# A change to a kernel

A Trainium2 kernel in Tile. Each change is traced through the code before it is run; then its result is given, and at the end why.

## The inputs

From the reference program:

~~~python
D_MODEL = 2048
BATCH = 1
SEQ = 256
DEPTH = 1
CHUNK = 64
N_MEM = 256
HG_WIDTH = D_MODEL // 2
HG_KDIM = 128
HG_HEADS = HG_WIDTH // HG_KDIM
HG_VDIM = HG_WIDTH // HG_HEADS
LRU_WIDTH = D_MODEL // 2
LRU_BLOCKS = 8
LRU_BLOCK = LRU_WIDTH // LRU_BLOCKS
CONV_WIDTH = 4
LRU_C = 8.0
XA_HEADS = 4
XA_HEAD_DIM = D_MODEL // XA_HEADS
D_FF = 256 * ((8 * D_MODEL // 3 + 255) // 256)
N_BRANCH = 2
IN_COLS = 4 * HG_WIDTH + 2 * LRU_WIDTH + N_BRANCH * D_MODEL
EPS = 1e-6
kernel_name = 'hybrid_hgrn2_rglru_gated_merge_macaron'
~~~

The reference program's inputs, by name, type and shape:

~~~text
x: float32 [1, 256, 2048]
mem: float32 [1, 256, 2048]
ffn1_norm: float32 [1, 2048]
ffn1_w_up: float32 [1, 2048, 11264]
ffn1_w_down: float32 [1, 5632, 2048]
mix_norm: float32 [1, 2048]
w_in: float32 [1, 2048, 10240]
b_gate: float32 [1, 2, 2048]
hgrn_lb_logits: float32 [2, 1024]
hgrn_norm: float32 [1, 1024]
conv_w: float32 [1, 4, 1024]
conv_b: float32 [1, 1024]
lru_wa: float32 [1, 8, 128, 128]
lru_ba: float32 [1, 1024]
lru_wx: float32 [1, 8, 128, 128]
lru_bx: float32 [1, 1024]
lru_lambda: float32 [1, 1024]
w_branch_a: float32 [1, 1024, 2048]
w_branch_b: float32 [1, 1024, 2048]
w_out: float32 [1, 2048, 2048]
xattn_norm: float32 [1, 2048]
mem_norm: float32 [1, 2048]
xattn_wq: float32 [1, 2048, 2048]
xattn_wkv: float32 [1, 2048, 4096]
xattn_wo: float32 [1, 2048, 2048]
ffn2_norm: float32 [1, 2048]
ffn2_w_up: float32 [1, 2048, 11264]
ffn2_w_down: float32 [1, 5632, 2048]
final_norm: float32 [2048]
~~~

## The kernel

This version passes the check below. Parts that the changes do not touch are left out, as marked.

~~~python
from contextlib import ExitStack, contextmanager
from itertools import count
import concourse.bass as bass
import concourse.tile as tile
from concourse import mybir
from concourse._compat import with_exitstack
F32 = mybir.dt.float32
F32R = mybir.dt.float32r
ACT = mybir.ActivationFunctionType
ALU = mybir.AluOpType
P = 128
T = 256
D = 2048
KT = D // P
DFF = 5632
FT = DFF // P
NG = DFF // 512
EPS = 1e-6
HEADS = 4
HD = D // HEADS
LEVELS = [1, 2, 4, 8, 16, 32, 64]
BACC = {"dynamic_dma_scratch_size": 1024}
VEC = {}
# ... lines 24 to 32 left out
NVEC = _at
PAD = 16
FIRST = [
# ... lines 36 to 47 left out
KINDS = {"p": "plain", "m": "mixed", "M": "mixed", "f": "fast", "a": "fast"}
def first(g):
    return [(KINDS[e[0]], g, int(e[1])) for e in FIRST[g].split()]
def ffn_order(every=False):
    out = [("mixed" if p > 5 else "fast", 0, p) for p in range(8)] if every else first(0)
    down = [("down", 0, 1, c, 0) for c in range(4)]
# ... lines 54 to 62 left out
    return out + [("down", NG - 2, 2, c, b) for c in range(4) for b in (NG - 2, NG - 1)]
def adds(name, e):
    return name == "ffn1" and e[0] == "fast" and f"a{e[2]}" in FIRST[e[1]]
def sums_ready(name, e):
    made = () if e[1] < 3 else (0, 5, 7) if e[1] % 2 else (0, 3, 5, 7)
    return name == "ffn2" and e[0] == "fast" and e[2] not in made
@with_exitstack
def block_kernel(ctx: ExitStack, tc: tile.TileContext, xT, xin, memT, vec, gfin, bgate, lruw, wu1, wd1, win, wv,
                 wg, wab, wout, wq, wk, wvm, wo, wu2, wd2, out_):
    nc = tc.nc
    pe, dve, act, sp = nc.tensor, nc.vector, nc.scalar, nc.sync
    def pool(name, bufs, **kw):
        return ctx.enter_context(tc.tile_pool(name=name, bufs=bufs, **kw))
    const = pool("const", 1)
# ... lines 77 to 80 left out
    small = pool("small", 2)
    psum = pool("psum", 8, space=bass.MemoryType.PSUM)
    kept = pool("kept", 1, space=bass.MemoryType.DRAM)
    scoped = {}
    @contextmanager
    def scope(**pools):
        with ExitStack() as inner:
            for name, bufs in pools.items():
                scoped[name] = inner.enter_context(tc.tile_pool(name=name, bufs=bufs, reuse_waits="tile"))
            yield
            for name in pools:
                del scoped[name]
    def slot(dt=F32, name="slot"):
        return slots.tile([P, 1024], dt, name=name, tag="slot")
    def t1(name="t1"):
        return scoped["tmp"].tile([P, T], F32, name=name, tag="t1")
    def bank(name="acc"):
        return psum.tile([P, 512], F32, name=name, tag="acc")
    vt = const.tile([P, NVEC], F32, name="vt")
    small_n = VEC["ident"][0]
    act.dma_start(vt[:, :small_n], vec[:, :small_n])
    def col(name, i=0, n=1):
        a = VEC[name][0] + i
        return vt[:, a:a + n]
    ones = const.tile([P, P], F32, name="ones")
    dve.memset(ones, 1.0)
    warm = bank("warm")
    for _ in range(16):
        pe.matmul(warm[:, :P], ones, ones, start=True, stop=True)
    eps = const.tile([P, 1], F32, name="eps")
    act.activation(eps, ones[:, :1], ACT.Copy, scale=EPS)
    xt = [const.tile([P, 4 * T], F32, name=f"x{q}") for q in range(4)]
    x = [xt[k // 4][:, (k % 4) * T:(k % 4 + 1) * T] for k in range(KT)]
    ident = col("ident", 0, P)
    done = {}
    def split(h, l, raw):
        done["high"] = act.activation(h, raw, ACT.Copy).ins
        done["low"] = dve.tensor_tensor(out=l, in0=raw, in1=h.bitcast(F32), op=ALU.subtract).ins
    def split_tiles():
        return hp.tile([P, 2048], F32R, name="h", tag="h"), lp.tile([P, 2048], F32R, name="l", tag="l")
    plan, ahead, made_ahead = [], [], []
    orders = {"ffn1": ffn_order(), "ffn2": ffn_order(every=True)}
    def plan_ffn(name, wu, wd):
        for e in orders[name]:
# ... lines 125 to 130 left out
            if sums_ready(name, e):
                kind = "ready"
                t = kept.tile([P, 2048], F32, name=f"t{e[1]}_{e[2]}")
# ... lines 134 to 136 left out
    def plan_columns(name, w, which):
        plan.extend(((name, i), w[i], "plain") for i in which)
    def plan_rows(name, w, g):
        plan.extend(((name, g, kq), w[g, kq], "plain") for kq in range(w.shape[1]))
    plan_ffn("ffn1", wu1, wd1)
    first_middle = len(plan)
    for hf in range(2):
# ... lines 144 to 147 left out
    for hf in range(2):
# ... lines 149 to 160 left out
    head, rest = [], {}
    def make_ahead(src, to):
        t = scoped["prep"].tile([P, 2048], F32, name="prep", tag="prep")
        nc.gpsimd.dma_start(t, src)
        yield
        b = [t[:, i * 512:(i + 1) * 512] for i in range(4)]
        with tc.issue_after(done["low"]):
            for o, x, y in ((1, 0, 1), (0, 0, 2), (2, 2, 1), (3, 3, 2)):
                dve.tensor_tensor(out=b[o], in0=b[x], in1=b[y], op=ALU.subtract)
        nc.gpsimd.dma_start(to, t)
        yield
    under_way = []
    def beside(i):
        if under_way and (i >= under_way[0][0] or "prep" not in scoped):
            next(under_way.pop(0)[1])
        if made_ahead and "prep" in scoped and i >= turn[0] and i < first_second - 4:
            turn[0] = i + (3 + len(made_ahead) % 2 if "scores" in scoped else 3 if len(made_ahead) % 3 else 2)
            steps = make_ahead(*made_ahead.pop(0))
            next(steps)
            under_way.append((i + (2 if "scores" in scoped else 3), steps))
# ... lines 181 to 204 left out
    def raw_tile():
        if "raw2" in scoped and next(loads) % 5 > 2:
            return scoped["raw2"].tile([P, 2048], F32, name="raw2", tag="raw2")
        if "raw1" in scoped and next(loads) % 4 == 3:
            return scoped["raw1"].tile([P, 2048], F32, name="raw1", tag="raw1")
        return rawp.tile([P, 2048], F32, name="raw", tag="raw")
    def begin_added(src):
        raw = raw_tile()
        l = lp.tile([P, 2048], F32R, name="l", tag="l")
        sp.dma_start(raw, src)
        act.activation(l, raw, ACT.Copy, scale=-1.0)
        nc.gpsimd.dma_start(l, src, accum_op=ALU.add)
        return raw, l
    def prepare(src, kind, cuts=1):
        if kind == "added":
            raw, l = begun.pop(0)
            h = hp.tile([P, 2048], F32R, name="h", tag="h")
            done["high"] = act.activation(h, raw, ACT.Copy).ins
            return h, l
        raw = raw_tile()
        n = 2048 // cuts
        if kind == "plain":
            h, l = split_tiles()
            for a in range(0, 2048, n):
                sp.dma_start(raw[:, a:a + n], src[:, a:a + n])
                split(h[:, a:a + n], l[:, a:a + n], raw[:, a:a + n])
            return h, l
        if kind == "ready":
            src, t = src
            sp.dma_start(raw[:, 512:], src[:, 512:])
            td = raw_tile()
            sp.dma_start(td, t)
        else:
            sp.dma_start(raw, src)
            if "raw2" in scoped:
                td = raw_tile()
            else:
                td = scoped["wide"].tile([P, 2048], F32, name="td", tag="wide")
# ... lines 243 to 254 left out
        th = hp.tile([P, 2048], F32R, name="h", tag="h")
        if "wide" in scoped:
            tl = scoped["wide"].tile([P, 2048], F32R, name="tl", tag="wide")
        else:
            tl = lp.tile([P, 2048], F32R, name="tl", tag="l")
# ... lines 260 to 262 left out
    def product(xs, *ws, late=()):
        accs = [bank() for _ in ws]
        def part(acc, w, ks):
            h, l = w
            for k in ks:
                pe.matmul(acc, h[:, k * P:(k + 1) * P], xs[k], start=k == 0, stop=False)
            flush(late)
            for k in ks:
                done["product"] = pe.matmul(acc[:, :T], l[:, k * P:(k + 1) * P], xs[k][:, :T], start=False,
                                            stop=k == KT - 1).ins
# ... lines 273 to 276 left out
        return accs
    def two_ahead(xs, name, i, at, late=()):
        if i == at:
            both = product(xs, weights(name, i), weights(name, i + 1), late=late)
            two_ahead.next = both[1]
            return both[0]
        return two_ahead.next if i == at + 1 else product(xs, weights(name, i))[0]
    def rows_product(accs, xs, w, k0, first, last):
        terms = [(xs[k0 + j], t, j) for j in range(4) for t in range(2)]
        h, l = ([v[:, j * 512:(j + 1) * 512] for j in range(4)] for v in w)
        for x, t, j in terms:
            pe.matmul(accs[t], x[:, t * P:][:, :P], h[j], start=first and j == 0, stop=False)
            pe.matmul(accs[t], x[:, T + t * P:][:, :P], h[j], start=False, stop=False)
        for x, t, j in terms:
            done["product"] = pe.matmul(accs[t], x[:, t * P:][:, :P], l[j], start=False, stop=last and j == 3).ins
    def flush(late):
        while late:
            late.pop(0)()
    def summed(acc, out=None, by=None):
        lo = t1("lo")
        act.activation(lo, acc[:, T:], ACT.Copy)
        out = t1("sum") if out is None else out
        dve.tensor_tensor(out=out, in0=acc[:, :T], in1=lo, op=ALU.add)
        if by is not None:
            dve.tensor_tensor(out=out, in0=out, in1=by, op=ALU.mult)
        return out
    class Operands:
        def __init__(self):
            self.tiles = []
            self.cur = None
        def new(self):
            if len(self.tiles) % 2 == 0:
                self.cur = slot(F32R, "ops")
            t = self.cur[:, (len(self.tiles) % 2) * 512:][:, :512]
            self.tiles.append(t)
            return t
        def add(self, src, gain=None):
            t = self.new()
            if gain is None:
                act.activation(t[:, :T], src, ACT.Copy)
                dve.tensor_tensor(out=t[:, T:], in0=src, in1=t[:, :T].bitcast(F32), op=ALU.subtract)
            else:
                act.activation(t[:, :T], src, ACT.Copy, scale=gain)
                dve.scalar_tensor_tensor(out=t[:, T:], in0=src, scalar=gain, in1=t[:, :T].bitcast(F32),
                                         op0=ALU.mult, op1=ALU.subtract)
            return t
        def add_two(self, acc):
            a = self.new()
            self.new()
            ov = self.cur.rearrange("p (z s c) -> p z s c", z=2, s=2)
            av = acc.rearrange("p (z c) -> p z c", z=2)
            act.activation(ov[:, :, 0], av, ACT.Copy)
            dve.tensor_tensor(out=ov[:, :, 1], in0=av, in1=ov[:, :, 0].bitcast(F32), op=ALU.subtract)
    class Squares:
        def __init__(self):
            self.ss = None
        def add(self, src):
            if self.ss is None:
                self.ss = scoped["norms"].tile([P, T], F32, name="ss", tag="ss", bufs=1)
                act.activation(self.ss, src, ACT.Square)
            else:
                s = t1("sq")
                act.activation(s, src, ACT.Square)
                dve.tensor_tensor(out=self.ss, in0=self.ss, in1=s, op=ALU.add)
        def rstd(self):
            acc = bank()
            pe.matmul(acc[:, :T], ones, self.ss, start=True, stop=True)
            std = t1("std")
            act.activation(std, acc[:, :T], ACT.Sqrt, bias=eps, scale=1.0 / D)
            r = scoped["norms"].tile([P, T], F32, name="rstd", tag="rstd")
            dve.reciprocal(out=r, in_=std)
            return r
        def rstd_tokens(self):
            acc = bank()
            for t in range(2):
                pe.matmul(acc[:, t:t + 1], self.ss[:, t * P:(t + 1) * P], ones[:, :1], start=True, stop=True)
            std = small.tile([P, 2], F32, name="stdt", tag="stdt")
            act.activation(std, acc[:, :2], ACT.Sqrt, bias=eps, scale=1.0 / D)
            r = small.tile([P, 2], F32, name="rtok", tag="rtok")
            dve.reciprocal(out=r, in_=std)
            return r
    FFN1_POOLS = dict(wide=3, hd=1, xd=2, raw1=1)
    FFN2_POOLS = dict(wide=2, raw2=2, hid=1, hd=1)
    class TokenSquares:
        def __init__(self):
            self.ss = small.tile([P, 8 + PAD], F32, name="sst", tag="sst")[:, :8]
        def add(self, c, ts=range(2)):
            for t in ts:
                name = "hd" if "hd" in scoped else "tmp2"
                junk = scoped[name].tile([P, 512], F32, name="junk", tag=name)
                act.activation(junk, xt[c][:, t * 512:(t + 1) * 512], ACT.Square,
                               accum_out=self.ss[:, t * 4 + c:t * 4 + c + 1])
        def rstd_tokens(self, ts=range(2)):
            std = small.tile([P, 2], F32, name="stdt", tag="stdt")
            r = small.tile([P, 2], F32, name="rtok", tag="rtok")
            a, n = ts[0], len(ts)
            s, q = std[:, a:a + n], r[:, a:a + n]
            dve.tensor_reduce(out=s, in_=self.ss[:, 4 * a:4 * (a + n)].rearrange("p (t c) -> p t c", t=n),
                              axis=mybir.AxisListType.X, op=ALU.add)
            act.activation(s, s, ACT.Sqrt, bias=eps, scale=1.0 / D)
            dve.reciprocal(out=q, in_=s)
            return r
    def root_ready(x):
        root = small.tile([P, 1], F32, name="root", tag="root")
        act.activation(root, x[:, :1], ACT.Abs)
        act.activation(root, root, ACT.Sqrt)
    def by_feature(r):
        diag = t1("diag")
        for t in range(2):
            dve.tensor_scalar(out=diag[:, t * P:(t + 1) * P], in0=ident, scalar1=r[:, t:t + 1], scalar2=None,
                              op0=ALU.mult)
        acc = bank()
        pe.matmul(acc[:, :T], ones, diag, start=True, stop=True)
        o = scoped["norms"].tile([P, T], F32, name="rstd", tag="rstd")
        act.activation(o, acc[:, :T], ACT.Copy)
        return o
    def turned(tile, which=range(2)):
        accs = [bank() for _ in which]
        for y, acc in zip(which, accs):
            for z in range(2):
                for t in range(2):
                    pe.transpose(acc[:, z * T + t * P:][:, :P], tile[:, t * 512 + (2 * y + z) * P:][:, :P], ident)
        return accs
    def normed(ops, c, gain):
        accs = turned(xt[c])
        for m in range(4):
            ops.add(accs[m // 2][:, m % 2 * T:][:, :T], col(gain, 4 * c + m))
    BOTH = [0, 2, 4, 6]
    xd = []
    def operand_pairs(src, gain, q, xg, out, every=False):
        for a in src:
            i = len(out)
            g = xg[:, i * 512:(i + 1) * 512]
            for z in range(2):
                act.activation(g[:, z * T:][:, :T], a[:, z * T:(z + 1) * T], ACT.Copy,
                               scale=col(gain, 4 * q + 2 * i + z))
            h, l = slot(F32R, "xh"), slot(F32R, "xl")
            split(h[:, :512], l[:, :512], g)
            less = None if i else (h[:, 512:768], l[:, 512:768])
            if every:
                less = None
                if q == 3:
                    if not i:
                        xd.append(slot(F32R, "xd"))
                    less = [xd[-1][:, a:a + 256] for a in (512 * i, 512 * i + 256)]
            elif 2 * q + i in BOTH:
                n = 512 * (BOTH.index(2 * q + i) % 2)
                if not n:
                    xd.append(scoped["xd"].tile([P, 1024], F32R, name="xd", tag="xd"))
                less = [xd[-1][:, a:a + 256] for a in (n, n + 256)]
            out.append(((h, l), less))
        def sums(which=((0, "less"), (0, "sums"), (1, "less"), (1, "sums"))):
            s = slot(name="xs")
            for i, ((h, l), less) in enumerate(out):
                a = [xg[:, i * 512 + j * P:][:, :P] for j in range(4)]
                def made(h, l, n, at, terms):
                    o = [s[:, at + j * P:][:, :P] for j in range(n)]
                    for j, (x, y, op) in enumerate(terms(o)):
                        dve.tensor_tensor(out=o[j], in0=x, in1=y, op=op)
                    split(h, l, s[:, at:at + n * P])
                if less and (i, "less") in which:
                    made(*less, 2, 0, lambda o: ((a[0], a[1], ALU.subtract), (a[2], a[3], ALU.subtract)))
                if (every or i or 2 * q in BOTH) and (i, "sums") in which:
                    if not every and not i and len(which) > 1:
                        s = slot(name="xs")
                    made(h[:, 512:], l[:, 512:], 4, 512 * i,
                         lambda o: ((a[1], a[3], ALU.add), (o[0], a[0], ALU.subtract),
                                    (a[1], a[0], ALU.subtract), (a[2], o[1], ALU.subtract)))
        return sums
    held = []
    def three(products, last=0, hold=False):
        for acc, (ah, al), (bh, bl), start, _ in products:
            pe.matmul(acc, ah, bh, start=start, stop=False)
            pe.matmul(acc, al, bh, start=False, stop=False)
        for acc, (ah, al), (bh, bl), _, stop in held + products[last:] + ([] if hold else products[:last]):
            pe.matmul(acc, ah, bl, start=False, stop=stop)
        held[:] = products[:last] if hold else []
    def part(pair, i, n):
        return [v[:, i * n:(i + 1) * n] for v in pair]
    PRODUCTS = {
# ... lines 457 to 461 left out
    def ffn(name, pairs, sq, then, begin=(), sums=()):
# ... lines 463 to 471 left out
        def activate(sg, gate, up, t):
            act.activation(sg, gate, ACT.Silu, scale=rstd[:, t:t + 1])
            dve.scalar_tensor_tensor(out=sg, in0=up, scalar=rstd[:, t:t + 1], in1=sg, op0=ALU.mult, op1=ALU.mult)
        def turn(g, hid):
            for y in range(2):
                acc = bank()
                for z in range(2):
                    for t in range(2):
                        pe.transpose(acc[:, z * T + t * P:][:, :P], hid[t][:, (2 * y + z) * P:][:, :P], ident)
                o = slot(F32R, "hidop")
                ov = o.rearrange("p (z s c) -> p z s c", z=2, s=2)
                av = acc.rearrange("p (z c) -> p z c", z=2)
                act.activation(ov[:, :, 0], av, ACT.Copy)
                dve.tensor_tensor(out=ov[:, :, 1], in0=av, in1=ov[:, :, 0].bitcast(F32), op=ALU.subtract)
                hids[2 * g + y] = o
        def tick():
            for i in range(len(late)):
                n, f = late.pop(0)
                if n > 1:
                    late.append((n - 1, f))
                else:
                    f()
        for at, e in enumerate(order):
# ... lines 495 to 497 left out
            if kind != "down":
# ... lines 499 to 501 left out
                for i, (a, b, n) in enumerate(PRODUCTS["ready" if sums_ready(name, e) else kind]):
# ... lines 503 to 505 left out
                    own, less = pairs[p]
                    products.append((accs[n], part(own, a, P) if a >= 0 else part(less, -1 - a, P), part(w[b // 4] if fast else w, b % 4, 512),
                                     u[0] == (p, i), u[-1] == (p, i)))
                three(products, 3 if adds(name, e) else 0, adds(name, e) and p == 6)
                last = at + 1 == len(order) or order[at + 1][1] != g or following == "down"
                ends = kind != "plain" and uses[g, 0][-1][0] == p
                if ends or last:
                    if ends or kind == "plain":
                        if "hid" in scoped:
                            ev = [scoped[n].tile([P, 1024], F32, name=n, tag=n) for n in ("hid", "hd")]
                            e0, e3, e1, e2 = (v[:, i:i + 512] for v in ev for i in (0, 512))
                        else:
                            ev = scoped["wide"].tile([P, 2048], F32, name="ev", tag="wide")
# ... lines 519 to 538 left out
            else:
# ... lines 540 to 542 left out
                for t in range(2):
# ... lines 544 to 549 left out
                    if block == first + n - 1:
                        o = xt[c][:, t * 512:(t + 1) * 512]
                        done["residual"] = dve.scalar_tensor_tensor(out=o, in0=accs["down"][t], scalar=0.5, in1=o,
                                                                    op0=ALU.mult, op1=ALU.add).ins
                        if block == NG - 1:
                            then(c, t)
            if sums:
                sums.pop(0)()
            if begin:
                begin.pop(0)()
            tick()
    pairs1, sq1 = [], TokenSquares()
    xq, sums1 = {}, []
    def head_x(p):
        q = p // 2
        if p % 2 == 0:
            xq[q] = slot(name="xf"), slot(name="xg"), []
        src, xg, out = xq[q]
        a = p % 2 * 512
        sp.dma_start(src[:, a:a + 512], xT[:, p * 512:(p + 1) * 512])
        sums = operand_pairs([src[:, a:a + 512]], "ffn1_norm", q, xg, out)
        if p % 2:
            sums1.append(sums)
        pairs1.append(out[-1])
    def head_residual(i):
        for c in (2 * i, 2 * i + 1):
            for t in range(2):
                sp.dma_start(xt[c][:, t * 512:(t + 1) * 512], xin[t * P:(t + 1) * P, c * 512:(c + 1) * 512])
            sq1.add(c)
        if i:
            sp.dma_start(vt[:, small_n:NVEC], vec[:, small_n:])
    head += [lambda p=p: head_x(p) for p in range(8)]
    for i in range(2):
        rest[4 + i] = lambda i=i: head_residual(i)
    for q, i in enumerate((3, 7, 8, 9)):
        rest[i] = lambda q=q: sums1[q](((0, "less"), (1, "sums")))
    def late_sums(q):
        with tc.issue_after(done["low"]):
            sums1[q](((0, "sums"),))
    for q, i in ((1, 16), (2, 17), (3, 26)):
        rest[i] = lambda q=q: late_sums(q)
    def first_sums():
        (h, l), _ = pairs1[0]
        s = slot(name="xs")
        a, o = ([s[:, n + j * P:][:, :P] for j in range(4)] for n in (0, 512))
        with tc.issue_after(done["low"]):
            dve.tensor_tensor(out=s[:, :512], in0=h[:, :512].bitcast(F32), in1=l[:, :512].bitcast(F32), op=ALU.add)
            for j, (x, y, op) in enumerate(((a[1], a[3], ALU.add), (o[0], a[0], ALU.subtract),
                                            (a[1], a[0], ALU.subtract), (a[2], o[1], ALU.subtract))):
                dve.tensor_tensor(out=o[j], in0=x, in1=y, op=op)
            split(h[:, 512:], l[:, 512:], s[:, 512:])
    rest[33] = first_sums
    par = const.tile([P, 96], F32, name="par")
    lb, oml, c8, nc8 = (par[:, i * 8:(i + 1) * 8] for i in range(4))
    w = [par[:, 32 + i * 8:40 + i * 8] for i in range(8)]
    def parameters():
        l0, l1, lam = col("lb0", 0, 8), col("lb1", 0, 8), col("lam", 0, 8)
        dve.tensor_tensor(out=w[0], in0=l0, in1=l1, op=ALU.max)
        dve.tensor_tensor(out=w[1], in0=l0, in1=w[0], op=ALU.subtract)
        dve.tensor_tensor(out=w[2], in0=l1, in1=w[0], op=ALU.subtract)
        act.activation(w[1], w[1], ACT.Exp)
        act.activation(w[2], w[2], ACT.Exp)
        dve.tensor_tensor(out=w[2], in0=w[1], in1=w[2], op=ALU.add)
        dve.reciprocal(out=w[2], in_=w[2])
        dve.tensor_tensor(out=lb, in0=w[1], in1=w[2], op=ALU.mult)
        dve.tensor_scalar(out=oml, in0=lb, scalar1=-1.0, scalar2=1.0, op0=ALU.mult, op1=ALU.add)
        act.activation(w[3], lam, ACT.Abs)
        act.activation(w[3], w[3], ACT.Exp, scale=-1.0)
        dve.tensor_scalar(out=w[4], in0=w[3], scalar1=2.0, scalar2=None, op0=ALU.add)
        dve.reciprocal(out=w[4], in_=w[4])
        dve.tensor_tensor(out=w[4], in0=w[3], in1=w[4], op=ALU.mult)
        dve.tensor_tensor(out=w[5], in0=w[4], in1=w[4], op=ALU.mult)
        dve.tensor_scalar(out=w[6], in0=w[5], scalar1=1.0 / 19, scalar2=None, op0=ALU.mult)
        for k in range(8, 0, -1):
            dve.scalar_tensor_tensor(out=w[6], in0=w[6], scalar=1.0 / (2 * k + 1), in1=w[5],
# ... lines 625 to 648 left out
    middle.enter_context(scope(tmp=6, tmp2=1, norms=2))
# ... lines 650 to 653 left out
    def pump(n):
        while n > 0 and side:
            try:
                with tc.issue_after(done["product"]):
                    n -= n if next(side[0]) else 1
            except StopIteration:
                side.pop(0)
    def heads(t):
        return t.rearrange("p (h t) -> p h t", h=4)
    Q, F, G, XB, GB = ({} for _ in range(5))
    v = [scoped["extra"].tile([P, 1024], F32, name=f"v{t}", tag="extra") for t in range(2)]
    rs = {}
    def proj(i):
        acc = two_ahead(xs, "in", i, 8, late2)
        if not rs:
            rs["t"] = sq2.rstd_tokens()
            rs["f"] = by_feature(rs["t"])
        return acc
    def unit_silu(to, base, i):
        hf, h = divmod(i, 4)
        if h == 0:
            to[hf] = slot(name="silu")
        s = summed(proj(base + i), by=rs["f"])
        o = heads(to[hf])[:, h]
        act.activation(o, s, ACT.Sigmoid)
        dve.tensor_tensor(out=o, in0=o, in1=s, op=ALU.mult)
    def unit_f(i):
        hf, h = divmod(i, 4)
        if h == 0:
            F[hf] = slot(name="f")
        s = summed(proj(8 + i), by=rs["f"])
        o = heads(F[hf])[:, h]
        act.activation(s, s, ACT.Sigmoid)
        dve.tensor_scalar(out=o, in0=s, scalar1=oml[:, i:i + 1], scalar2=lb[:, i:i + 1], op0=ALU.mult, op1=ALU.add)
    def unit_plain(to, base, i):
        hf, h = divmod(i, 4)
        if h == 0:
            to[hf] = slot(name="plain")
        summed(proj(base + i), out=heads(to[hf])[:, h], by=rs["f"])
    vacc = {}
    def unit_v(g, kq):
        if kq == 0:
            vacc[g] = [bank(), bank()]
        rows_product(vacc[g], xs, weights("v", g, kq), 4 * kq, kq == 0, kq == 3)
        if kq == 3:
            for t in range(2):
                act.activation(v[t][:, g * 512:(g + 1) * 512], vacc[g][t], ACT.Copy, scale=rs["t"][:, t:t + 1])
# ... lines 701 to 715 left out
    Y = {}
    S = scoped["scores"].tile([P, 3 * 512], F32, name="S", tag="S")
    dve.memset(S[:, :1024], 0.0)
    def hgrn(hf):
# ... lines 720 to 745 left out
        tot, at = f, 0
# ... lines 747 to 781 left out
        acc = bank()
# ... lines 783 to 787 left out
        for pair in range(2):
            os, squares = [], []
            for z in range(2):
                h = pair * 2 + z
                c = (hf * 4 + h) * P
                o = bank()
                pe.matmul(o[:, :T], v[0][:, c:c + P], Sv[:, ::2, h, :], start=True, stop=False)
                pe.matmul(o[:, P:T], v[1][:, c:c + P], Sv[:, 1, h, :], start=False, stop=True)
                os.append(o)
                s = t1("osq")
                act.activation(s, o[:, :T], ACT.Square)
                squares.append(s)
            yield True
            ss = bank()
            for z in range(2):
                pe.matmul(ss[:, z * T:(z + 1) * T], ones, squares[z], start=True, stop=True)
            std = scoped["tmp2"].tile([P, 512], F32, name="ostd", tag="part")
            act.activation(std, ss, ACT.Sqrt, bias=eps, scale=1.0 / P)
            yield
            for z in range(2):
                h = pair * 2 + z
                o = heads(y)[:, h]
                r = std[:, z * T:(z + 1) * T]
                dve.reciprocal(out=r, in_=r)
# ... lines 812 to 815 left out
    def room():
        while under_way:
            next(under_way.pop(0)[1])
        parts.close()
        parts.enter_context(scope(prep=3))
        return
        yield
    def lru(hf):
        xb = heads(XB[hf])
        xc, r, i, a = slot(name="xc"), slot(name="r"), slot(name="i"), slot(name="a")
        lw = slot(name="lw")
        sp.dma_start(lw, lruw[:, hf * 1024:(hf + 1) * 1024])
        for n in range(4):
# ... lines 829 to 834 left out
            yield
        yield True
        for to, wi, bias in ((r, 0, "ba"), (i, 4, "bx")):
            for n in range(4):
                if n % 2 == 0:
                    acc = bank()
                o = acc[:, n % 2 * T:][:, :T]
                pe.matmul(o, lw[:, (wi + n) * P:(wi + n + 1) * P], heads(xc)[:, n], start=True, stop=True)
                act.activation(heads(to)[:, n], o, ACT.Sigmoid, bias=col(bias, hf * 4 + n))
        for n in range(4):
            b = hf * 4 + n
            act.activation(heads(a)[:, n], heads(r)[:, n], ACT.Exp, scale=c8[:, b:b + 1])
            act.activation(heads(r)[:, n], heads(r)[:, n], ACT.Tanh, scale=nc8[:, b:b + 1])
        m = slot(name="m")
        act.activation(m, a, ACT.Square)
        dve.scalar_tensor_tensor(out=m, in0=m, scalar=1.0, in1=r, op0=ALU.add, op1=ALU.mult)
# ... lines 851 to 866 left out
    for hf in range(2):
# ... lines 868 to 873 left out
    for hf in range(2):
# ... lines 875 to 882 left out
    def branch_a():
        for h in range(8):
            ys.add(heads(Y["a", h // 4])[:, h % 4])
            yield
# ... lines 887 to 894 left out
    def merge(c, accs):
        m = slot(name="merge")
        for t in range(2):
            o = m[:, t * 512:(t + 1) * 512]
            g = [gates[2 * c + b][:, t * 512:(t + 1) * 512] for b in range(2)]
            dve.tensor_tensor(out=o, in0=accs[0][t], in1=g[0], op=ALU.mult)
            dve.tensor_tensor(out=g[1], in0=accs[1][t], in1=g[1], op=ALU.mult)
            dve.tensor_tensor(out=o, in0=o, in1=g[1], op=ALU.add)
        def turn():
            for acc in turned(m):
                merged.add_two(acc)
        late.append(turn)
# ... lines 907 to 915 left out
    def to_residual(c, accs):
        for t in range(2):
            o = xt[c][:, t * 512:(t + 1) * 512]
            dve.tensor_tensor(out=o, in0=accs[t], in1=o, op=ALU.add)
# ... lines 920 to 929 left out
        late.append(lambda c=c: normed(xs3, c, "xattn_norm"))
# ... lines 931 to 933 left out
        acc = two_ahead(xs3.tiles, "q", m, 0, late)
# ... lines 935 to 947 left out
        acc = two_ahead(ms.tiles, "k", m, 0)
# ... lines 949 to 952 left out
    def scores(h):
        p = slot(name="p")
        pv = p.rearrange("p (t m) -> p t m", t=4)
        for t in range(2):
# ... lines 957 to 963 left out
            st = small.tile([P, 4], F32, name="st", tag="st", bufs=4)
# ... lines 965 to 971 left out
        acc = bank()
# ... lines 973 to 984 left out
    for g in range(4):
# ... lines 986 to 989 left out
        for t in range(2):
            s = slot(F32R, "vs")
            f = scoped["tmp2"].tile([P, 512], F32, name="vf", tag="part")
# ... lines 993 to 998 left out
    for h in range(HEADS):
        for j in range(4):
            acc = bank()
            for t in range(2):
                ps = probs[h][:, t * 512:(t + 1) * 512]
                s = vs[h, t]
                pe.matmul(acc, s[:, j * P:(j + 1) * P], ps, start=(t == 0), stop=False)
                pe.matmul(acc[:, :T], s[:, 512 + j * P:512 + (j + 1) * P], ps[:, :T], start=False, stop=(t == 1))
            os.add(summed(acc))
    pairs2, sums2, sq4 = [], [], TokenSquares()
    def to_ffn(c):
        out = []
        sums2.append(operand_pairs(turned(xt[c]), "ffn2_norm", c, slot(name="xg"), out, every=True))
        pairs2.extend(out)
        if c < 2:
            sums2.pop(0)()
    out3 = []
    def to_ffn_half(y):
        if not y:
            out3.append(slot(name="xg"))
            out3.append([])
        sums = operand_pairs(turned(xt[3], [y]), "ffn2_norm", 3, *out3, every=True)
        pairs2.append(out3[1][-1])
        if y:
            sums2.extend(lambda n=n: sums(((0, n), (1, n))) for n in ("less", "sums"))
    for c in range(4):
        accs = [bank(), bank()]
# ... lines 1026 to 1029 left out
        sq4.add(c)
        late += [lambda c=c: to_ffn(c)] if c < 3 else [lambda y=y: to_ffn_half(y) for y in range(2)]
    middle.close()
    assert not made_ahead and not under_way
    sq5 = TokenSquares()
    gains = []
    def to_out(c, t):
        if c % 2 == t == 0:
            gains.append(slot(name="gfin"))
            sp.dma_start(gains[-1], gfin[:, c * 512:c * 512 + 1024])
        g = gains[c // 2][:, c % 2 * 512:][:, :512]
        sq5.add(c, [t])
        y = [xt[i][:, t * 512:(t + 1) * 512] for i in range(4)]
        if c < 3:
            dve.tensor_tensor(out=y[c], in0=y[c], in1=g, op=ALU.mult)
        if c == 2 and t:
            root_ready(y[c])
        if c == 3:
            r = sq5.rstd_tokens([t])[:, t:t + 1]
            dve.scalar_tensor_tensor(out=y[3], in0=y[3], scalar=r, in1=g, op0=ALU.mult, op1=ALU.mult)
            act.activation(y[0], y[0], ACT.Copy, scale=r)
            dve.tensor_scalar(out=y[2], in0=y[2], scalar1=r, scalar2=None, op0=ALU.mult)
            act.activation(y[1], y[1], ACT.Copy, scale=r)
            for i, q in ((3, sp), (0, act), (2, sp), (1, act)):
                q.dma_start(out_[t * P:(t + 1) * P, i * 512:(i + 1) * 512], y[i])
    with scope(**FFN2_POOLS):
        ffn("ffn2", pairs2, sq4, to_out, late, sums2)
def _layout(inputs):
    import numpy as np
    a = {k: np.asarray(v) for k, v in inputs.items()}
    def columns(w):
        k, m = w.shape
        return np.ascontiguousarray(w.reshape(k // P, P, m // P, P).transpose(2, 1, 0, 3)).reshape(m // P, P, k)
    def rows(w):
        m = w.shape[1]
        w = w.reshape(-1, 4, P, m // 512, 512).transpose(3, 0, 2, 1, 4)
        return np.ascontiguousarray(w).reshape(m // 512, -1, P, 2048)
    def up(w):
        w = w.reshape(8, 2, P, 2, NG, 512)[:, :, :, ::-1]
        return np.ascontiguousarray(w.transpose(4, 0, 2, 1, 3, 5)).reshape(NG, 8, P, 2048)
    def down(w):
        w = w.reshape(NG, 4, P, 4, 512)
        return np.ascontiguousarray(w.transpose(0, 3, 2, 1, 4)).reshape(NG, 4, P, 2048)
    def by_turns(u, v):
        return np.ascontiguousarray(np.stack([t.reshape(-1, 4, 512) for t in (u, v)], axis=2)).reshape(-1, 2 * D)
    def features(t):
        return np.ascontiguousarray(t[0].T.reshape(KT, P, T).transpose(1, 0, 2)).reshape(P, KT * T)
    def vector(t):
        return t.reshape(-1, P).T
    vec = np.zeros((P, NVEC), np.float32)
    def put(name, t):
        at, n = VEC[name]
        vec[:, at:at + n] = t
    for name in ("ffn1_norm", "mix_norm", "xattn_norm", "mem_norm", "ffn2_norm", "hgrn_norm", "conv_w", "conv_b"):
        put(name, vector(a[name][0]))
    put("lb0", vector(a["hgrn_lb_logits"][0]))
    put("lb1", vector(a["hgrn_lb_logits"][1]))
    put("ba", vector(a["lru_ba"][0]))
    put("bx", vector(a["lru_bx"][0]))
    put("lam", vector(a["lru_lambda"][0]))
    put("ident", np.eye(P, dtype=np.float32))
    s, t = np.arange(P)[:, None] % 32, np.arange(32)[None, :]
    masks = [s == t] + [s // n == 2 * (t[:, :16] // n) for n in LEVELS[:5]]
    put("masks", np.concatenate(masks, axis=1).astype(np.float32))
    w = a["w_in"][0]
    win = columns(np.concatenate([w[:, :2048], w[:, 3072:6144]], axis=1))
    wg = rows(by_turns(w[:, 6144:8192], w[:, 8192:]))
    bgate = by_turns(*(np.broadcast_to(b, (P, D)) for b in a["b_gate"][0]))
    lruw = np.stack([a["lru_wa"][0].reshape(2, 4, P, P), a["lru_wx"][0].reshape(2, 4, P, P)], axis=1)
    lruw = lruw.transpose(3, 0, 1, 2, 4)
    wab = rows(by_turns(a["w_branch_a"][0], a["w_branch_b"][0]))
    wkv = a["xattn_wkv"][0]
    return {
        "xT": features(a["x"]), "xin": np.ascontiguousarray(a["x"][0]), "memT": features(a["mem"]), "vec": vec,
        "gfin": np.ascontiguousarray(np.broadcast_to(a["final_norm"], (P, D))),
        "bgate": bgate,
        "lruw": np.ascontiguousarray(lruw).reshape(P, 16 * P),
        "wu1": up(a["ffn1_w_up"][0]), "wd1": down(a["ffn1_w_down"][0]),
        "win": win, "wv": rows(w[:, 2048:3072]), "wg": wg, "wab": wab, "wout": rows(a["w_out"][0]),
        "wq": columns(a["xattn_wq"][0]), "wk": columns(wkv[:, :D]), "wvm": rows(wkv[:, D:]),
        "wo": rows(a["xattn_wo"][0]),
        "wu2": up(a["ffn2_w_up"][0]), "wd2": down(a["ffn2_w_down"][0]),
    }
def kernel(**inputs):
# ... lines 1114 to 1118 left out
    args = [
        nc.dram_tensor(n, t.shape, mybir.dt.from_np(t.dtype), kind="ExternalInput").ap() for n, t in arrays.items()
    ]
    args.append(nc.dram_tensor("out", (T, D), F32, kind="ExternalOutput").ap())
# ... lines 1123 to 1126 left out
def unlayout(o):
    return o.reshape(1, T, D)
~~~

## The check

Each version is built for the chip and then run in the instruction-level simulator with its race detector on. The run must end, and the outputs must be finite and agree with the reference within bounds. A version can fail by a data race, a semaphore race, a deadlock, NaN or inf, wrong values, a read of memory that it has not written, or a refusal by the build. The simulator fills memory that was never written with NaN and refuses most reads of bytes that still belong to an earlier tile. Tile gives a tile its slot at its first write; tiles of one tag take their slots in the order in which the code first writes them, while other ready work may be reordered; a deadlock over slots is found when the kernel is built. The race detector takes semaphore waits and drains, with what follows from them, as order. Queue order serves between TensorE's matmuls and transposes, except in the row-tile case below; on another engine it does not order a compute instruction's write after an earlier compute instruction's read, whatever the distance. It also counts as data races, when nothing orders them, two engines on one PSUM bank and 32-partition quadrant, reads included; two matmuls from different row tiles of one tiling mode into one bank and quadrant; and two Pool instructions in which different Q7 cores both read or both write the same 16 partitions, the cores being counted from each operand's start partition. A wait on an engine's compute instruction covers its earlier compute instructions. Most reads of SBUF or PSUM bytes last written under another tensor's name are refused, padding included.

## Change 1, to the kernel above

~~~diff
--- before.py
+++ after.py
@@ -98,17 +98,18 @@
         return psum.tile([P, 512], F32, name=name, tag="acc")
     vt = const.tile([P, NVEC], F32, name="vt")
     small_n = VEC["ident"][0]
-    act.dma_start(vt[:, :small_n], vec[:, :small_n])
     def col(name, i=0, n=1):
         a = VEC[name][0] + i
         return vt[:, a:a + n]
     ones = const.tile([P, P], F32, name="ones")
     dve.memset(ones, 1.0)
     warm = bank("warm")
-    for _ in range(16):
+    for _ in range(9):
         pe.matmul(warm[:, :P], ones, ones, start=True, stop=True)
     eps = const.tile([P, 1], F32, name="eps")
     act.activation(eps, ones[:, :1], ACT.Copy, scale=EPS)
+    ones_r = const.tile([P, P], F32R, name="onesr")
+    act.activation(ones_r, ones, ACT.Copy)
     xt = [const.tile([P, 4 * T], F32, name=f"x{q}") for q in range(4)]
     x = [xt[k // 4][:, (k % 4) * T:(k % 4 + 1) * T] for k in range(KT)]
     ident = col("ident", 0, P)
@@ -227,7 +228,16 @@
             h, l = split_tiles()
             for a in range(0, 2048, n):
                 sp.dma_start(raw[:, a:a + n], src[:, a:a + n])
-                split(h[:, a:a + n], l[:, a:a + n], raw[:, a:a + n])
+                if opening and not pairs1[0][1] and not a and cuts > 1 and len(pairs1) == 1:
+                    dve.tensor_scalar(out=h[:, :n], in0=raw[:, :n], scalar1=1.0, scalar2=None, op0=ALU.mult)
+                    for z in range(2):
+                        v = [t[:, z * T:(z + 1) * T] for t in opening]
+                        dve.scalar_tensor_tensor(out=v[2], in0=v[0], scalar=gain1(z), in1=v[1].bitcast(F32),
+                                                 op0=ALU.mult, op1=ALU.subtract)
+                    done["low"] = dve.tensor_tensor(out=l[:, :n], in0=raw[:, :n], in1=h[:, :n].bitcast(F32),
+                                                    op=ALU.subtract).ins
+                else:
+                    split(h[:, a:a + n], l[:, a:a + n], raw[:, a:a + n])
             return h, l
         if kind == "ready":
             src, t = src
@@ -403,15 +413,18 @@
             ops.add(accs[m // 2][:, m % 2 * T:][:, :T], col(gain, 4 * c + m))
     BOTH = [0, 2, 4, 6]
     xd = []
-    def operand_pairs(src, gain, q, xg, out, every=False):
+    def operand_pairs(src, gain, q, xg, out, every=False, made=None):
         for a in src:
             i = len(out)
             g = xg[:, i * 512:(i + 1) * 512]
             for z in range(2):
                 act.activation(g[:, z * T:][:, :T], a[:, z * T:(z + 1) * T], ACT.Copy,
-                               scale=col(gain, 4 * q + 2 * i + z))
-            h, l = slot(F32R, "xh"), slot(F32R, "xl")
-            split(h[:, :512], l[:, :512], g)
+                               scale=gain(4 * q + 2 * i + z))
+            if made:
+                h, l = made
+            else:
+                h, l = slot(F32R, "xh"), slot(F32R, "xl")
+                split(h[:, :512], l[:, :512], g)
             less = None if i else (h[:, 512:768], l[:, 512:768])
             if every:
                 less = None
@@ -444,10 +457,12 @@
                                     (a[1], a[0], ALU.subtract), (a[2], o[1], ALU.subtract)))
         return sums
     held = []
-    def three(products, last=0, hold=False):
-        for acc, (ah, al), (bh, bl), start, _ in products:
-            pe.matmul(acc, ah, bh, start=start, stop=False)
-            pe.matmul(acc, al, bh, start=False, stop=False)
+    def three(products, last=0, hold=False, apart=0):
+        high = [(acc, ah, bh, start) for acc, (ah, al), (bh, bl), start, _ in products]
+        low = [(acc, al, bh, False) for acc, (ah, al), (bh, bl), _, _ in products]
+        for i in range(len(high) + apart):
+            for acc, a, b, start in high[i:i + 1] + (low[i - apart:i - apart + 1] if i >= apart else []):
+                pe.matmul(acc, a, b, start=start, stop=False)
         for acc, (ah, al), (bh, bl), _, stop in held + products[last:] + ([] if hold else products[:last]):
             pe.matmul(acc, ah, bl, start=False, stop=stop)
         held[:] = products[:last] if hold else []
@@ -506,7 +521,8 @@
                     own, less = pairs[p]
                     products.append((accs[n], part(own, a, P) if a >= 0 else part(less, -1 - a, P), part(w[b // 4] if fast else w, b % 4, 512),
                                      u[0] == (p, i), u[-1] == (p, i)))
-                three(products, 3 if adds(name, e) else 0, adds(name, e) and p == 6)
+                three(products, 3 if adds(name, e) else 0, adds(name, e) and p == 6,
+                      2 if at == 0 and name == "ffn1" else 0)
                 last = at + 1 == len(order) or order[at + 1][1] != g or following == "down"
                 ends = kind != "plain" and uses[g, 0][-1][0] == p
                 if ends or last:
@@ -559,15 +575,31 @@
                 begin.pop(0)()
             tick()
     pairs1, sq1 = [], TokenSquares()
-    xq, sums1 = {}, []
+    xq, sums1, opening = {}, [], []
+    def gain1(k):
+        return opening[0][:, 512 + k:513 + k]
     def head_x(p):
         q = p // 2
         if p % 2 == 0:
             xq[q] = slot(name="xf"), slot(name="xg"), []
         src, xg, out = xq[q]
         a = p % 2 * 512
-        sp.dma_start(src[:, a:a + 512], xT[:, p * 512:(p + 1) * 512])
-        sums = operand_pairs([src[:, a:a + 512]], "ffn1_norm", q, xg, out)
+        if p == 0:
+            opening.append(slot(name="xf")[:, :528])
+            sp.dma_start(opening[0], xT[:, :528])
+            opening.extend((slot(F32R, "xh"), slot(F32R, "xl")))
+            for z in range(2):
+                act.activation(opening[1][:, z * T:][:, :T], opening[0][:, z * T:][:, :T], ACT.Copy, scale=gain1(z))
+            sums = None
+            pairs1.append(((opening[1], opening[2]), None))
+            return
+        sp.dma_start(src[:, a:a + 512], xT[:, 16 + p * 512:16 + (p + 1) * 512])
+        if p == 1:
+            operand_pairs([opening[0][:, :512]], gain1, 0, xg, out, made=opening[1:])
+            pairs1[0] = out[-1]
+        if p == 6:
+            sp.dma_start(vt[:, :small_n], vec[:, :small_n])
+        sums = operand_pairs([src[:, a:a + 512]], gain1, q, xg, out)
         if p % 2:
             sums1.append(sums)
         pairs1.append(out[-1])
@@ -579,8 +611,8 @@
         if i:
             sp.dma_start(vt[:, small_n:NVEC], vec[:, small_n:])
     head += [lambda p=p: head_x(p) for p in range(8)]
-    for i in range(2):
-        rest[4 + i] = lambda i=i: head_residual(i)
+    for i, at in enumerate((5, 7)):
+        rest[at] = lambda i=i: head_residual(i)
     for q, i in enumerate((3, 7, 8, 9)):
         rest[i] = lambda q=q: sums1[q](((0, "less"), (1, "sums")))
     def late_sums(q):
@@ -608,13 +640,14 @@
         dve.tensor_tensor(out=w[1], in0=l0, in1=w[0], op=ALU.subtract)
         dve.tensor_tensor(out=w[2], in0=l1, in1=w[0], op=ALU.subtract)
         act.activation(w[1], w[1], ACT.Exp)
-        act.activation(w[2], w[2], ACT.Exp)
+        last = act.activation(w[2], w[2], ACT.Exp).ins
         dve.tensor_tensor(out=w[2], in0=w[1], in1=w[2], op=ALU.add)
         dve.reciprocal(out=w[2], in_=w[2])
         dve.tensor_tensor(out=lb, in0=w[1], in1=w[2], op=ALU.mult)
         dve.tensor_scalar(out=oml, in0=lb, scalar1=-1.0, scalar2=1.0, op0=ALU.mult, op1=ALU.add)
-        act.activation(w[3], lam, ACT.Abs)
-        act.activation(w[3], w[3], ACT.Exp, scale=-1.0)
+        with tc.issue_after(last):
+            act.activation(w[3], lam, ACT.Abs)
+            act.activation(w[3], w[3], ACT.Exp, scale=-1.0)
         dve.tensor_scalar(out=w[4], in0=w[3], scalar1=2.0, scalar2=None, op0=ALU.add)
         dve.reciprocal(out=w[4], in_=w[4])
         dve.tensor_tensor(out=w[4], in0=w[3], in1=w[4], op=ALU.mult)
@@ -794,13 +827,17 @@
                 pe.matmul(o[:, :T], v[0][:, c:c + P], Sv[:, ::2, h, :], start=True, stop=False)
                 pe.matmul(o[:, P:T], v[1][:, c:c + P], Sv[:, 1, h, :], start=False, stop=True)
                 os.append(o)
-                s = t1("osq")
+                s, h = t1("osq"), scoped["tmp"].tile([P, T], F32R, name="osqh", tag="t1")
                 act.activation(s, o[:, :T], ACT.Square)
-                squares.append(s)
+                act.activation(h, s, ACT.Copy)
+                l = scoped["tmp"].tile([P, T], F32R, name="osql", tag="t1")
+                dve.tensor_tensor(out=l, in0=s, in1=h.bitcast(F32), op=ALU.subtract)
+                squares.append((h, l))
             yield True
             ss = bank()
             for z in range(2):
-                pe.matmul(ss[:, z * T:(z + 1) * T], ones, squares[z], start=True, stop=True)
+                for i, s in enumerate(squares[z]):
+                    pe.matmul(ss[:, z * T:(z + 1) * T], ones_r, s, start=i == 0, stop=i == 1)
             std = scoped["tmp2"].tile([P, 512], F32, name="ostd", tag="part")
             act.activation(std, ss, ACT.Sqrt, bias=eps, scale=1.0 / P)
             yield
@@ -838,9 +875,11 @@
             for n in range(4):
                 if n % 2 == 0:
                     acc = bank()
-                o = acc[:, n % 2 * T:][:, :T]
-                pe.matmul(o, lw[:, (wi + n) * P:(wi + n + 1) * P], heads(xc)[:, n], start=True, stop=True)
-                act.activation(heads(to)[:, n], o, ACT.Sigmoid, bias=col(bias, hf * 4 + n))
+                pe.matmul(acc[:, n % 2 * T:][:, :T], lw[:, (wi + n) * P:(wi + n + 1) * P], heads(xc)[:, n],
+                          start=True, stop=True)
+                for m in (n - 1, n) if n % 2 else ():
+                    act.activation(heads(to)[:, m], acc[:, m % 2 * T:][:, :T], ACT.Sigmoid,
+                                   bias=col(bias, hf * 4 + m))
         for n in range(4):
             b = hf * 4 + n
             act.activation(heads(a)[:, n], heads(r)[:, n], ACT.Exp, scale=c8[:, b:b + 1])
@@ -1006,9 +1045,11 @@
                 pe.matmul(acc[:, :T], s[:, 512 + j * P:512 + (j + 1) * P], ps[:, :T], start=False, stop=(t == 1))
             os.add(summed(acc))
     pairs2, sums2, sq4 = [], [], TokenSquares()
+    def gain2(k):
+        return col("ffn2_norm", k)
     def to_ffn(c):
         out = []
-        sums2.append(operand_pairs(turned(xt[c]), "ffn2_norm", c, slot(name="xg"), out, every=True))
+        sums2.append(operand_pairs(turned(xt[c]), gain2, c, slot(name="xg"), out, every=True))
         pairs2.extend(out)
         if c < 2:
             sums2.pop(0)()
@@ -1017,7 +1058,7 @@
         if not y:
             out3.append(slot(name="xg"))
             out3.append([])
-        sums = operand_pairs(turned(xt[3], [y]), "ffn2_norm", 3, *out3, every=True)
+        sums = operand_pairs(turned(xt[3], [y]), gain2, 3, *out3, every=True)
         pairs2.append(out3[1][-1])
         if y:
             sums2.extend(lambda n=n: sums(((0, n), (1, n))) for n in ("less", "sums"))
@@ -1032,26 +1073,43 @@
     middle.close()
     assert not made_ahead and not under_way
     sq5 = TokenSquares()
-    gains = []
+    gains, more, put_off = [], {}, []
     def to_out(c, t):
         if c % 2 == t == 0:
             gains.append(slot(name="gfin"))
             sp.dma_start(gains[-1], gfin[:, c * 512:c * 512 + 1024])
         g = gains[c // 2][:, c % 2 * 512:][:, :512]
         sq5.add(c, [t])
+        if c == 2:
+            b = more.setdefault(t, small.tile([P, 2], F32, name=f"more{t}", tag=f"more{t}"))
+            dve.tensor_reduce(out=b[:, :1], in_=sq5.ss[:, 4 * t:4 * t + 3], axis=mybir.AxisListType.X, op=ALU.add)
+            dve.tensor_scalar(out=b[:, 1:], in0=b[:, :1], scalar1=1.0 / D, scalar2=EPS, op0=ALU.mult, op1=ALU.add)
         y = [xt[i][:, t * 512:(t + 1) * 512] for i in range(4)]
         if c < 3:
             dve.tensor_tensor(out=y[c], in0=y[c], in1=g, op=ALU.mult)
         if c == 2 and t:
             root_ready(y[c])
         if c == 3:
-            r = sq5.rstd_tokens([t])[:, t:t + 1]
-            dve.scalar_tensor_tensor(out=y[3], in0=y[3], scalar=r, in1=g, op0=ALU.mult, op1=ALU.mult)
-            act.activation(y[0], y[0], ACT.Copy, scale=r)
-            dve.tensor_scalar(out=y[2], in0=y[2], scalar1=r, scalar2=None, op0=ALU.mult)
-            act.activation(y[1], y[1], ACT.Copy, scale=r)
-            for i, q in ((3, sp), (0, act), (2, sp), (1, act)):
-                q.dma_start(out_[t * P:(t + 1) * P, i * 512:(i + 1) * 512], y[i])
+            st = small.tile([P, 2], F32, name="stdt", tag="stdt")
+            r = st[:, 1:]
+            scaled = slot(name="scaled")[:, :512]
+            dve.tensor_tensor(out=scaled, in0=y[3], in1=g, op=ALU.mult)
+            act.activation(st[:, :1], sq5.ss[:, 4 * t + 3:4 * t + 4], ACT.Sqrt, bias=more[t][:, 1:], scale=1.0 / D)
+            dve.reciprocal(out=r, in_=st[:, :1])
+            if t:
+                with tc.issue_after(done["residual"]):
+                    flush(put_off)
+            def scale(i, o):
+                if i > 1:
+                    dve.tensor_scalar(out=o, in0=o, scalar1=r, scalar2=None, op0=ALU.mult)
+                else:
+                    act.activation(o, o, ACT.Copy, scale=r)
+                sp.dma_start(out_[t * P:(t + 1) * P, i * 512:(i + 1) * 512], o)
+            for i, o in ((3, scaled), (0, y[0]), (2, y[2]), (1, y[1])):
+                if t or i != 2:
+                    scale(i, o)
+                else:
+                    put_off.append(lambda: scale(2, y[2]))
     with scope(**FFN2_POOLS):
         ffn("ffn2", pairs2, sq4, to_out, late, sums2)
 def _layout(inputs):
@@ -1074,6 +1132,9 @@
         return np.ascontiguousarray(np.stack([t.reshape(-1, 4, 512) for t in (u, v)], axis=2)).reshape(-1, 2 * D)
     def features(t):
         return np.ascontiguousarray(t[0].T.reshape(KT, P, T).transpose(1, 0, 2)).reshape(P, KT * T)
+    def first(gain, t):
+        t = features(t)
+        return np.concatenate([t[:, :512], vector(gain), t[:, 512:]], axis=1)
     def vector(t):
         return t.reshape(-1, P).T
     vec = np.zeros((P, NVEC), np.float32)
@@ -1100,7 +1161,7 @@
     wab = rows(by_turns(a["w_branch_a"][0], a["w_branch_b"][0]))
     wkv = a["xattn_wkv"][0]
     return {
-        "xT": features(a["x"]), "xin": np.ascontiguousarray(a["x"][0]), "memT": features(a["mem"]), "vec": vec,
+        "xT": first(a["ffn1_norm"][0], a["x"]), "xin": np.ascontiguousarray(a["x"][0]), "memT": features(a["mem"]), "vec": vec,
         "gfin": np.ascontiguousarray(np.broadcast_to(a["final_norm"], (P, D))),
         "bgate": bgate,
         "lruw": np.ascontiguousarray(lruw).reshape(P, 16 * P),
~~~

### Trace

1. Hunks, in the diff's order.
 - Setup: the early `vt[:, :small_n]` load goes, warm matmuls drop from 16 to 9, and `ones_r` [128,128] F32R is added to `const`.
 - `prepare`: a branch for the very first cut of the opening weight, writing `h`, `l` and `opening[2]` on VectorE.
 - `operand_pairs`: `gain` becomes a function and `made` supplies an existing h/l pair.
 - `three`: high and low matmuls may be offset by `apart`; `ffn` passes 2 for its first entry.
 - `head_x`: slot `opening[0]` holds 512 columns of features plus 16 of gains; later `xT` columns shift by 16; `vt[:, :small_n]` is loaded at p=6.
 - Residual schedule: `rest` keys 4 and 5 become 5 and 7.
 - `parameters`: `issue_after(last)` around two ACTIVATEs.
 - `hgrn`: squares become high/low F32R pairs, tag `t1`.
 - `lru`: both sigmoids of a bank follow both matmuls.
 - FFN2: `gain2`.
 - `to_out`: tiles `more0`/`more1`, slot `scaled`, list `put_off`, all output DMAs on SP.
 - `_layout`: `first` builds the [128, 4112] `xT`.

2. Layout of `xT`. `first` concatenates 512 + 16 + 3584 = 4112 columns. p=0 reads `xT[:, :528]`. p=1 reads 16+512=528 to 1040. p=7 reads 3600 to 4112, the end. `gain1(15)` is column 527 of the opening slot, the last of 528. `vector` is defined after `first` but called later. All in bounds.

3. Opening operands. p=0: `pairs1` becomes `[((opening[1], opening[2]), None)]`, and ScalarE writes the high part. Who writes `opening[2]`? Only the `prepare` branch, when `len(pairs1) == 1` and `cuts > 1`: `v[2] = x * gain - high`, two halves of 256, covering 512 columns. Whether the opening weight comes with `cuts > 1` right after p=0 is in left-out lines of `weights`, so that is not settled here. The weight halves stay consistent: VectorE writes `h[:, :n]` rounded to F32R, then `l = raw - h`.

4. p=1: `operand_pairs(..., made=opening[1:])` with empty `out` gives i=0, writes `xg[:, :512]`, and skips the split. `BOTH` contains 0, so `less` becomes two `xd` slices and `pairs1[0]` is replaced with the same h and l. The second call has i=1 and appends `pairs1[1]`. Does the parameter `made` clash with the inner `def made`? The inner one is local to `sums`, so no. The discarded first `sums` is harmless: the kept one enumerates both entries of the same `out` list.

5. `three` with `apart=2`: for N products the loop runs N+2 trips. Trip 0 issues high 0, trip 2 issues high 2 and low 0, and trip N+1 issues low N-1. Does a low ever precede its own accumulator's start? low j comes at trip j+2, high j at trip j, so each low follows the high that opens its product. Across products sharing an accumulator, the start is carried by the earliest use. PSUM writes land in issue order on TensorE, as the Trainium skill's page on PSUM states.

6. The residual schedule. Before: `rest[4 + i]`, keys 4 and 5. After: `for i, at in enumerate((5, 7)): rest[at] = lambda i=i: head_residual(i)`, so `rest[5]` is `head_residual(0)` and `rest[7]` is `head_residual(1)`. Is key 7 free? The next printed lines are `for q, i in enumerate((3, 7, 8, 9)):` and `rest[i] = lambda q=q: sums1[q](((0, "less"), (1, "sums")))`. They run immediately afterwards. `rest` is created by `head, rest = [], {}`, a plain dict, so the assignment for q=1 replaces the entry at 7.

7. State of the dict then: 3 → sums1[0], 5 → head_residual(0), 7 → sums1[1], 8 → sums1[2], 9 → sums1[3], then 16, 17, 26 and 33. `head_residual(1)` is in no entry, and it is called nowhere else in the printed code. In the version before, keys 4 and 5 did not meet 3, 7, 8 or 9, so both calls survived.

8. What `head_residual(1)` did:
 - c=2 and c=3: `sp.dma_start(xt[c][:, t*512:...], xin[...])`, four transfers filling all of `xt[2]` and `xt[3]`;
 - `sq1.add(2)` and `sq1.add(3)`, writing columns 2, 3, 6 and 7 of `sq1.ss`;
 - `if i:` the load `vt[:, small_n:NVEC]`, which starts at `VEC["ident"][0]` and so brings the identity.
 Does another line write these bytes? The p=6 load covers only `vt[:, :small_n]`. `xt[2]` and `xt[3]` otherwise get only in-place updates such as `in1=o` in `done["residual"]`, which read first. Nothing else adds to `sq1.ss`.

9. The readers remain. FFN1's row scale comes from `sq1`; `rstd_tokens` reduces `self.ss[:, 4*a:4*(a+n)]`, eight columns for both t, four of them never written. FFN1's `turn` transposes with `ident`, whose bytes were never loaded. The down-projection for c=2 and 3 computes `0.5 * acc + o` with `o` in an unloaded `xt[c]`. The exact call of `rstd_tokens` is in left-out `ffn` lines, but `turn` and the residual update are printed. Each reads memory filled with NaN on any schedule.

10. `hgrn` tiles. Per head `osq`, `osqh` and `osql` come from tag `t1`, with `tmp=6`. A pair takes six; each `osq` is finished once VectorE has made its low part, and the high and low tiles end with the `ss` matmuls. The matmul operands are both F32R, the first with `start=i == 0`. Whether other `t1` tiles are held across the yields lies partly in left-out lines; no certain fault appears.

11. `lru`: for odd n the loop reads both halves of the bank after both matmuls, which removes the interleaving of PE writes and ScalarE reads. Both halves are written by then.

12. `to_out`. At c=2, columns 4t to 4t+2 of `sq5.ss` are all written, because the last downs go c=0..3. `more[t]` holds sum/D + EPS, and the square root at c=3 adds the fourth term: the same norm. `put_off` closes over its own call's `scale`, `y` and `r`; the t=0 and t=1 `stdt` tiles fit the two buffers of `small`. `done["residual"]` is a VectorE instruction already traced.

13. Weighing. The lost `head_residual(1)` is certain and is met early, inside FFN1. Other places either close or rest on left-out lines. Though NaN would spread from these bytes, the root event, met first, is a read of bytes nobody wrote: `sq1.ss`, `ident` and `xt[2..3]`. The forecast is failure by a read of unwritten memory.

Verdict before the run: it reads memory that it has not written, or goes out of bounds (chance of passing: 3 in 100).

### Result

The version read memory that it had not written, or went out of bounds.

~~~text
RuntimeError: Attempt to read data for sbuf tensor sst_157 (id: 14) accessed memory that's partially uninitialized
~~~

## Trying a fix

Steps 6 to 9 found this fault. `sst_157` is a tile that `TokenSquares` names `sst`, here most likely that of `sq1`, whose columns 2, 3, 6 and 7 only the overwritten `rest[7]` would have filled: hence "partially uninitialized". The second residual call needs a key of its own.

~~~diff
--- before.py
+++ after.py
@@ -612,5 +612,5 @@
             sp.dma_start(vt[:, small_n:NVEC], vec[:, small_n:])
     head += [lambda p=p: head_x(p) for p in range(8)]
-    for i, at in enumerate((5, 7)):
+    for i, at in enumerate((5, 6)):
         rest[at] = lambda i=i: head_residual(i)
     for q, i in enumerate((3, 7, 8, 9)):
~~~

Keys 5 and 6 meet none of 3, 7, 8, 9, 16, 17, 26 and 33, so both residual calls survive and fill `sq1.ss`, `xt[2]`, `xt[3]` and the identity columns. No tile is added, and key 6 lies one past the old key 5. That every key is served, and before the first reader, rests on left-out lines. A race in the rewritten `hgrn` or `to_out` may have been hidden, but the printed code shows none. Chance of passing: 88 in 100.

The patched version passed the check.

The run confirms that both residual calls run and that key 6 is served, which the try left to left-out lines; the patched version was not run on a chip. It cures the fault and gives up only key 7 for the second call; by the code (not run), one callback under key 7 that makes both `head_residual(1)` and the call of `sums1[1]` would also mend it. "No tile is added" is false against the failing version: the restored call makes four `junk` tiles.

## Why change 1 failed

The deciding rule is Python's, seen in the code: a plain dict keeps one value for each key, and a later assignment replaces the earlier one silently. Before the change, keys 4 and 5 lay apart from the keys of the sums. The refusal of unwritten bytes is the checker's. By the code a chip would be harmed too (not run): whatever lay in those bytes would enter the norm, the transposes and the residual.

The trace in hindsight. Steps 6 to 9 decided it, and they hold.

Step 3 is false in one phrase: "Who writes `opening[2]`? Only the `prepare` branch". `first_sums` also writes it, through `split(h[:, 512:], l[:, 512:], s[:, 512:])`, since `l` there is `opening[2]`. The branch is the writer of columns 0 to 511 only. Step 1 is too wide in "`ffn` passes 2 for its first entry": the condition `at == 0 and name == "ffn1"` gives 2 to FFN1 alone, and FFN2 gets 0.

Step 3 on `cuts`, step 9 on the call of `rstd_tokens` and step 10 on other `t1` tiles rested on left-out lines. The patched version keeps the changes of steps 3, 5, 10, 11 and 12, so the check accepts them together; this settles nothing about a chip. No second fault showed.

To carry over. When a change moves callbacks to new keys of a dict used as a schedule, list every other key assigned, before or after, and check that no callback still needed is replaced. For a callback that is overwritten, list the loads and accumulator columns it alone supplied.
